# A change to a kernel

A Trainium2 kernel in raw Bass. Each change is traced through the code before it is run; then its result is given, and at the end why.

## The inputs

From the reference program:

~~~python
D_MODEL = 1024
BATCH = 1
SEQ = 256
DEPTH = 2
N_META = 16
N_MIXERS = 2
N_A_LAYERS = (DEPTH + 1) // 2
N_B_LAYERS = DEPTH // 2
DA_HEADS = 8
DA_HEAD_DIM = D_MODEL // (2 * DA_HEADS)
DA_V_DIM = 2 * DA_HEAD_DIM
Q_BLOCK = 128
SUBLN_EPS = 1e-5
RW_HEAD_DIM = 64
RW_HEADS = D_MODEL // RW_HEAD_DIM
RW_DECAY_LORA = 64
RW_AAA_LORA = 64
RW_GATE_LORA = 160
RW_N_MIX = 6
RW_LNX_EPS = 64e-5
D_FF = 2816
N_EXPERTS = 8
TOP_K = 2
D_FF_EXPERT = 3584
LN_EPS = 1e-5
DEEPNORM_ALPHA = (2.0 * DEPTH) ** 0.25
DEEPNORM_BETA = (8.0 * DEPTH) ** -0.25
N_EVEN = (DEPTH + 1) // 2
N_ODD = DEPTH // 2
MLA_HEADS = 8
MLA_Q_RANK = 384
MLA_KV_RANK = 256
MLA_NOPE = 64
MLA_ROPE = 32
MLA_V = 64
MLA_QK = MLA_NOPE + MLA_ROPE
RET_HEADS = 8
RET_DK = 64
RET_DV = 64
RET_CHUNK = 128
RET_DECAY_BASE = 5.0
GLA_HEADS = 4
GLA_DK = 128
GLA_DV = 256
GLA_GATE_RANK = 16
GLA_TAU = 16.0
GLA_CHUNK = 64
CONV_W = 3
ROPE_THETA = 10000.0
EPS = 1e-6
EVEN_OUT = MLA_HEADS * MLA_V + RET_HEADS * RET_DV
def setup_inputs(seed=0):
    out = dict(first_inputs(seed))
    for name, value in second_inputs(seed + 1).items():
        if name != "x":
            out[name + "_2"] = value
    return out
def setup_inputs(seed=0):
    import zlib
    import numpy as np
    out = dict(_drawn_inputs(seed))
    spreads = {}
    factors = {'attn_lam_k2': 5.596,
     'attn_subln_g': 2.674,
     'rw_k_k': 3.286,
     'rw_lnx_g': 3.473,
     'rw_lnx_b': 3.015,
     'mla_q_norm_2': 8.0,
     'mla_kv_norm_2': 8.0,
     'mla_q_head_norm_2': 8.0,
     'mla_k_head_norm_2': 8.0,
     'ret_out_norm_2': 18.808,
     'mix_norm_odd_2': 2.926,
     'gla_b_gate_fwd_2': 3.871,
     'gla_b_gate_bwd_2': 3.927,
     'gla_out_norm_2': 19.209,
     'ffn_conv_b_2': 13.97,
     'ffn_norm_2': 8.0}
    for name, (base, spread) in spreads.items():
        noise = np.random.default_rng([zlib.crc32(name.encode()), seed]).standard_normal(out[name].shape)
        drawn = base * np.exp(spread * noise) if base else spread * noise
        out[name] = __import__('jax').numpy.asarray(drawn.astype(out[name].dtype))
    for name, factor in factors.items():
        out[name] = (out[name] * factor).astype(out[name].dtype)
    return out
~~~

## The kernel

This version passes the check below. Parts that the changes do not touch are left out, as marked.

~~~python
import numpy as np
import concourse.bass as bass
from concourse import mybir
from contextlib import ExitStack, nullcontext
D, T0, T1, C = 1024, 272, 256, 56
FF, FE, NE = 2816, 3584, 8
ALPHA = float(4.0 ** 0.25)
LAM_INIT = 0.8 - 0.6 * float(np.exp(0.0))
BW = 3072
RING = 3
SLOTS = 2
PIECE = 1024
# ... lines 13 to 113 left out
        p.append((n, 8, fm(lambda inp, n=n: inp[f"rw_{n}"][0])))
# ... lines 115 to 134 left out
    at, out = 0, {}
    for name, n, _ in items:
# ... lines 137 to 140 left out
    at, n = columns(items)
# ... lines 142 to 146 left out
def consts():
    f = np.float32
    p = np.arange(128)
    e8 = np.arange(8)
    def full(n):
        return lambda _: np.full((128, 128), 1.0 / n, f)
    blk = ((p[:, None] // 64) == (p[None, :] // 64)).astype(f)
    i64, j64 = np.arange(64)[None, :], (p % 64)[:, None]
    c = [("ident", 128, lambda _: np.eye(128, dtype=f)),
         ("o1024", 128, full(1024)), ("o128", 128, full(128)), ("o256", 128, full(256)), ("o384", 128, full(384)),
         ("blk", 128, lambda _: blk), ("blk64", 128, lambda _: blk / f(64)),
         ("gm0", 64, lambda _: (j64 <= i64).astype(f)), ("gm1", 64, lambda _: (j64 > i64).astype(f))]
# ... lines 159 to 164 stand in the diff
def distances():
    q = np.arange(384).reshape(3, 128).T
    negd = -np.abs(q[:, :, None] - np.arange(T0)[None, None, :]).astype(np.float32)
    return [("negd", 3 * T0, lambda _: negd.reshape(128, -1))]
def relatives():
    j2 = np.arange(256).reshape(2, 128).T
    rel = (np.arange(256)[None, None, :] - j2[:, :, None]).astype(np.float32)
    return [("relp", 512, lambda _: np.maximum(rel, 0).reshape(128, -1)),
            ("reln", 512, lambda _: np.maximum(-rel, 0).reshape(128, -1))]
def scan_consts():
    f = np.float32
    s, t = (np.arange(128) % 64)[:, None], np.arange(64)[None, :]
    c = [("gm0", 2 * C, lambda _: np.concatenate([s < t[:, 0:C], s <= t[:, 0:C]], axis=1).astype(f)),
         ("gm1", 2 * C, lambda _: np.concatenate([s > t[:, 0:C], s >= t[:, 0:C]], axis=1).astype(f)),
         ("id2", 64, lambda _: (s == t).astype(f))]
    for lv in range(6):
        def level(a, b, lv=lv):
            return ((a >> (lv + 1)) == (b >> (lv + 1))) & (((a >> lv) & 1) == 0) & (((b >> lv) & 1) == 1)
        c.append((f"lu{lv}", 64, lambda _, level=level: level(s, t).astype(f)))
        c.append((f"ld{lv}", 64, lambda _, level=level: level(t, s).astype(f)))
# ... lines 185 to 188 left out
    for n, a in (("begin0", at0), ("begin1", at1)):
        c.append((n, T0, lambda _, a=a: np.broadcast_to(a[None], (128, T0))))
    c.append(("w2", D, lambda inp: np.reshape(inp["rw_w2"][0], (128, D))))
    c.append(("a2", D, lambda inp: np.reshape(inp["rw_a2"][0], (128, D))))
    return c
def moe_consts():
    p = np.arange(128)
    f = np.float32
    return [("iota", 128, lambda _: np.broadcast_to(p.astype(f)[None], (128, 128))),
            ("lt", 128, lambda _: (p[:, None] < p[None, :]).astype(f)),
# ... lines 199 to 206 stand in the diff
    def __init__(self, sem):
        self.sem, self.n, self.at = sem, 0, {}
    def on(self, *key):
        self.n += 1
        if key:
            assert self.at.setdefault(key, self.n) == self.n, key
        return self.sem, 1
    def mark(self, *key):
        assert self.at.setdefault(key, self.n) == self.n, key
    def now(self):
        return self.sem, self.n
# ... lines 218 to 223 left out
    def wait_ge(self, *events):
        for sem, v in events:
            if v > self.past.get(id(sem), 0):
                self.eng.wait_ge(sem, v)
                self.past[id(sem)] = v
# ... lines 229 to 244 left out
        self.at, self.gone = {}, {}
# ... lines 246 to 248 left out
    def take(self, key, n=1):
        b = self.turn
        if b % n or b + n > 8:
            b = -(-b // n) * n % 8
        self.turn = (b + n) % 8
        free = [ev for k in self.held[b:b + n] if k is not None for ev in self.gone.get(k, ())]
        self.held[b:b + n] = [key] * n
        self.at[key] = b
        return b, free
# ... lines 258 to 260 left out
def split_plan(blocks):
    flat = [(t, bi, x) for bi, (b, _) in enumerate(blocks) for t, x in b]
    high, low, slot, before = {}, {}, {}, {}
    at = {"next": 0, "piece": 0, "low": None, "ahead": True}
    held = [None] * SLOTS
    def low_part(turn):
        if at["low"]:
            low.setdefault(turn, []).append(at["low"])
            at["low"] = None
# ... lines 270 to 309 left out
def build(nc, x_d, ws_d, par_d, con_d, dis_d, scn_d, rel_d, ow_d, moe_d, pos_d, out_d):
    fp32, i32, u32, f32r = mybir.dt.float32, mybir.dt.int32, mybir.dt.uint32, mybir.dt.float32r
    ALU, ACT, AX = mybir.AluOpType, mybir.ActivationFunctionType, mybir.AxisListType
    MUL, ADD, SUB, MAXO = ALU.mult, ALU.add, ALU.subtract, ALU.max
    ctx = ExitStack()
    with ctx:
# ... lines 316 to 322 left out
        par_t, con_t, pos_t = sb("par", [128, np_]), sb("con", [128, nc_]), sb("pos", [128, 8], i32)
        flag_t = sb("flag", [128, 8], i32)[:, 0:1]
        xt = sb("xt", [128, 8 * T0])
        AB = 8 * T0
        XW = AB + 112
        NL = 2 * SLOTS * BW + 4 * XW
# ... lines 329 to 334 left out
        scan_t = sb("scan_t", [128, NL])
# ... lines 336 to 346 left out
        ps_t = ctx.enter_context(nc.psum_tensor("ps", [128, 8, 512], fp32))
        PS = ps_t[:, :, :]
        def par(n):
            return par_t[:, pc[n][0]:pc[n][0] + pc[n][1]]
        def con(n):
            return con_t[:, cc[n][0]:cc[n][0] + cc[n][1]]
        def cut(t, off, *shape):
            n = int(np.prod(shape))
            assert off + n <= t.shape[1], (off, shape, t.shape)
            v = t[:, off:off + n]
            if len(shape) == 2:
                v = v.rearrange("p (a b) -> p a b", a=shape[0])
            if len(shape) == 3:
                v = v.rearrange("p (a b c) -> p a b c", a=shape[0], b=shape[1])
            return v
        def at(off, *shape):
            return cut(arena, off, *shape)
        def bc(v, *shape):
            return v.broadcast_to([v.shape[0], *shape])
        def f32(v):
            return v.bitcast(fp32)
        pe, dv, ac, po = (Signal(sem(f"s_{n}_done")) for n in ("pe", "dve", "act", "pool"))
        s_in = {n: sem(f"s_in_{n}") for n in ("x", "par", "con", "pos", "dis", "scn", "rel", "ow", "moe")}
        IN_X, IN_PAR, IN_CON, IN_POS, IN_DIS, IN_SCN, IN_REL, IN_OW, IN_MOE = (
# ... lines 371 to 376 left out
        psum = Banks()
        every = [pe, dv, ac, po, *few_of, *many_of]
        def bar(*key):
            return [s[key] for s in (pe, dv, ac, po)]
# ... lines 381 to 383 left out
        for n, (t, _, _) in enumerate(flat):
# ... lines 385 to 397 left out
        def split_low(w, e, turn, *free):
            for bi, p in low_at.get(turn, ()):
                if p != 2:
                    c, s = piece_of(bi, p), slot_of[bi]
                    w.wait_ge(ac["high", bi, p], *slot_free(bi), *free)
                    e.tensor_tensor(sl[s][:, c], ring[:, bi % RING, c], f32(sh[s][:, c]), SUB).then_inc(*dv.on("low", bi, p))
        def split_low_pool(w, e, turn, *free):
            for bi, p in low_at.get(turn, ()):
                if p == 2:
                    c, s = piece_of(bi, p), slot_of[bi]
                    w.wait_ge(ac["high", bi, p], *slot_free(bi), *free)
                    e.tensor_tensor(sl[s][:, c], ring[:, bi % RING, c], f32(sh[s][:, c]), SUB).then_inc(*po.on("low", bi, p))
# ... lines 410 to 426 left out
        def high_part(e, x, k, src):
            n = src.shape[1]
            e.activation(x.h[:, k:k + n, :], src, ACT.Copy).then_inc(*ac.on("high", x.name, k))
        def low_part(w, e, x, k, src):
            n = src.shape[1]
            w.wait_ge(ac["high", x.name, k], dv.now())
            e.tensor_tensor(x.l[:, k:k + n, :], src, f32(x.h[:, k:k + n, :]), SUB).then_inc(*dv.on("low", x.name, k))
# ... lines 434 to 470 left out
        def colsum_pe(w, e, key, mat, src, n, T, *begin):
            b, free = psum.take(key)
            w.wait_ge(*free, IN_CON, *begin)
            for k in range(n):
                last = e.matmul(PS[:, b, 0:T], con(mat), src[:, k, :], start=k == 0, stop=k == n - 1)
            last.then_inc(*pe.on(*key))
        def layer_norm_pe(w, e, key, src, tmp, T, *begin):
# ... lines 478 to 480 left out
            for k in range(8):
                w.wait_ge(ac[key, "square", k])
                last = e.matmul(PS[:, b, 0:T], con("o1024"), tmp[:, k, :], start=k == 0, stop=k == 7)
            last.then_inc(*pe.on(key, "var"))
        def layer_norm_dve(w, e, key, src, dst, small, T, g, x):
            b = psum[key, "mean"]
            for k in range(8):
                w.wait_ge(pe[key, "mean"], dv.now())
                e.tensor_tensor(src[:, k, :], src[:, k, :], PS[:, b, 0:T], SUB).then_inc(*dv.on(key, "centred", k))
            psum.gone[key, "mean"] = [dv.now()]
            b = psum[key, "var"]
            w.wait_ge(pe[key, "var"], dv.now())
            e.tensor_scalar(small, PS[:, b, 0:T], 1e-5, None, ADD).then_inc(*dv.on(key, "eps"))
            psum.gone[key, "var"] = [dv.now()]
            w.wait_ge(ac[key, "root"])
            e.reciprocal(small, small).then_inc(*dv.on())
            w.wait_ge(IN_PAR)
            for k in range(8):
                w.wait_ge(dv.now())
                e.scalar_tensor_tensor(out=src[:, k, :], in0=src[:, k, :], scalar=par(g)[:, k:k + 1], in1=small, op0=MUL, op1=MUL).then_inc(
# ... lines 501 to 503 left out
        def layer_norm_act(w, e, key, src, dst, tmp, small, bb, x, *free):
            for k in range(8):
                w.wait_ge(dv[key, "centred", k])
                e.activation(tmp[:, k, :], src[:, k, :], ACT.Square).then_inc(*ac.on(key, "square", k))
            w.wait_ge(dv[key, "eps"])
            e.activation(small, small, ACT.Sqrt).then_inc(*ac.on(key, "root"))
            for k in range(8):
                w.wait_ge(dv[key, "scaled", k])
                e.activation(dst[:, k, :], src[:, k, :], ACT.Identity, bias=par(bb)[:, k:k + 1]).then_inc(*ac.on(key, "out", k))
# ... lines 513 to 515 left out
        def rms_norm_pe(w, e, key, tmp, n, T, mat):
            b, free = psum.take((key, "var"))
            w.wait_ge(*free, IN_CON)
            for k in range(n):
                w.wait_ge(ac[key, "square", k])
# ... lines 521 to 536 left out
            e.tensor_scalar(small, PS[:, b, 0:T], 1e-6, None, ADD).then_inc(*dv.on(key, "eps"))
# ... lines 538 to 547 left out
        def staged(n, stages):
            for step in range(n + stages - 1):
                for j in range(stages - 1, -1, -1):
                    if 0 <= step - j < n:
                        yield j, step - j
# ... lines 553 to 615 left out
        def attention_dve(w, e):
# ... lines 617 to 677 left out
            e.tensor_scalar(lam[:, 6:7], par("subln"), 1.0 - LAM_INIT, None, MUL).then_inc(*dv.on())
            for j, h in staged(8, 4):
                if j == 1:
                    w.wait_ge(pe["sub", h], dv.now())
                    e.tensor_scalar(Qa[:, h, :], PS[:, psum["sub", h], 0:T0], 1e-5, None, ADD).then_inc(*dv.on("sub eps", h))
                    psum.gone["sub", h] = [dv.now()]
                if j == 2:
                    w.wait_ge(ac["sub root", h], dv.now())
                    e.reciprocal(Qa[:, h, :], Qa[:, h, :]).then_inc(*dv.on())
# ... lines 687 to 699 left out
        def attention_act(w, e):
# ... lines 701 to 747 left out
            for j, h in staged(8, 4):
                if j == 0:
                    w.wait_ge(ac["values", h], pe["scores", 23])
                    e.activation(Qa[:, h, :], Oa[:, h, :], ACT.Square).then_inc(*ac.on("sub squares", h))
                if j == 1:
                    w.wait_ge(dv["sub eps", h])
                    e.activation(Qa[:, h, :], Qa[:, h, :], ACT.Sqrt).then_inc(*ac.on("sub root", h))
# ... lines 755 to 775 left out
        def hidden_pool(w, e, H, f, src, ready):
            w.wait_ge(ready, ac["hidden", H.name, f])
            e.tensor_tensor(H.l[:, f, :], src, f32(H.h[:, f, :]), SUB).then_inc(*po.on("hidden", H.name, f))
# ... lines 779 to 788 left out
        def ffn_act(w, e):
            w.wait_ge(*bar("attention"))
            for n, i in enumerate(tiles["ffn_gu"]):
                f, s = n // 2, f_sg[n // 2 % 2]
                split_high(w, e, i)
                if n % 2 == 0:
                    w.wait_ge(pe["ffn_gu", n], *([po["hidden", "ffn", f - 2]] if f > 1 else []))
                    e.activation(s[:, 0, :], PS[:, psum["ffn_gu", n], 0:T0], ACT.Sigmoid).then_inc(*ac.on("ffn sigmoid", f))
# ... lines 797 to 822 left out
        def ffn_pool(w, e):
            w.wait_ge(*bar("attention"))
# ... lines 825 to 832 left out
        Rr, Kr, KK, Vr, Yb = (at(i * AB, 8, T0) for i in range(5))
        DP = Yb
        hid_o = 5 * AB
        HW, HA, HG, HG2 = (at(hid_o + i * T0, T0) for i in range(4))
        tail_o = hid_o + 4 * T0
# ... lines 838 to 852 left out
        def project_dve(w, e):
            w.wait_ge(*bar("ffn"))
            e.tensor_scalar(DP[:, :, 0:1], X[:, :, 0:1], -1.0, None, MUL).then_inc(*dv.on())
            e.tensor_tensor(DP[:, :, 1:T0], X[:, :, 0:T0 - 1], X[:, :, 1:T0], SUB).then_inc(*dv.on())
            def step(m, k):
                if k:
                    low_part(w, e, x_mix[m], k - 1, XS[:, (k - 1) % 4, None, :])
                if k < 8:
                    v = XS[:, k % 4, :]
                    before = ac["high", f"mix{m}", k - 4] if k > 3 else ac["high", f"mix{m - 1}", k + 4] if m else None
                    w.wait_ge(dv.now(), IN_PAR, *([before] if before else []))
                    e.scalar_tensor_tensor(out=v, in0=DP[:, k, :], scalar=par(f"mu0{m}")[:, k:k + 1], in1=X[:, k, :], op0=MUL, op1=ADD).then_inc(*dv.on())
                    w.wait_ge(dv.now(), po["next difference"])
                    e.scalar_tensor_tensor(out=v, in0=DN[:, k, :], scalar=par(f"mu1{m}")[:, k:k + 1], in1=v, op0=MUL, op1=ADD).then_inc(*dv.on("mixed", m, k))
# ... lines 867 to 883 left out
            for j, k in staged(8, 3):
                if j == 0:
                    w.wait_ge(ac["rkv1", 7])
                    e.tensor_scalar(KK[:, k, :], Kr[:, k, :], par("k_k")[:, k:k + 1], None, MUL).then_inc(*dv.on("kk", k))
                if j == 2:
                    w.wait_ge(ac["kk root", k])
                    e.tensor_scalar(nrm[:, k, :], nrm[:, k, :], 1e-12, None, MAXO).then_inc(*dv.on())
                    w.wait_ge(dv.now())
                    e.reciprocal(nrm[:, k, :], nrm[:, k, :]).then_inc(*dv.on())
                    w.wait_ge(dv.now())
                    e.tensor_tensor(KK[:, k, :], KK[:, k, :], nrm[:, k, :], MUL).then_inc(*dv.on())
            dv.mark("project")
        def project_act(w, e):
            w.wait_ge(*bar("ffn"))
# ... lines 898 to 918 left out
            e.activation(HW, PS[:, psum["lw", 0], 0:T0], ACT.Tanh).then_inc(*ac.on())
# ... lines 920 to 924 left out
            e.activation(HA, PS[:, psum["la", 0], 0:T0], ACT.Copy).then_inc(*ac.on())
            psum.gone["la", 0] = [ac.now()]
            for n, i in enumerate(tiles["lg"]):
# ... lines 928 to 930 left out
                e.activation((HG, HG2[0:32])[n], PS[0:r, psum["lg", n], 0:T0], ACT.Sigmoid).then_inc(*ac.on())
                psum.gone["lg", n] = [ac.now()]
            for j, k in staged(8, 3):
                if j == 0:
                    w.wait_ge(dv["kk", k])
                    e.activation(nrm[:, k, :], KK[:, k, :], ACT.Square).then_inc(*ac.on("kk square", k))
                if j == 1:
                    w.wait_ge(pe["kk", k])
                    e.activation(nrm[:, k, :], PS[:, psum["kk", k], 0:T0], ACT.Sqrt).then_inc(*ac.on("kk root", k))
                    psum.gone["kk", k] = [ac.now()]
            ac.mark("project")
        def project_pool(w, e):
            w.wait_ge(*bar("ffn"))
            e.tensor_scalar(DN[:, :, T0 - 1:T0], X[:, :, T0 - 1:T0], -1.0, None, MUL).then_inc(*po.on())
            e.tensor_tensor(DN[:, :, 0:T0 - 1], X[:, :, 1:T0], X[:, :, 0:T0 - 1], SUB).then_inc(*po.on("next difference"))
# ... lines 946 to 953 left out
        def sn(name):
            return scn[:, sc[name][0]:sc[name][0] + sc[name][1]]
        ka_rest = cut(scan_t, 8 * 8 * T0 + ns, 8)
        ring_flat = ring[:, :, :].rearrange("p a b -> p (a b)")
        class Direction:
            def __init__(self, n, t, o):
# ... lines 960 to 973 left out
                self.mask = sn(f"gm{n}")
                self.x_level, self.y_level = ("lu", "ld") if n == 0 else ("ld", "lu")
                self.x_side, self.y_side = (1, 0) if n == 0 else (0, 1)
        dirs = [Direction(0, ring_flat, 0), Direction(1, arena, tail_o)]
# ... lines 978 to 984 left out
            return v.rearrange("q i (b s m) -> q i b s m", s=2, m=m)[:, :, :, s, :]
        def halves(v, lv):
            return v.rearrange("q (i b m) -> q i b m", i=8, m=2 ** lv)
        def level_mask(name, lv, s):
            m = side(sn(f"{name}{lv}").bitcast(u32), lv, s)
            return m[:, None, :, :].broadcast_to([128, 8, 32 // 2 ** lv, 2 ** lv])
# ... lines 991 to 1000 stand in the diff
            return c < 3 if n == 0 else c > 2
        def scan_pe(w, e):
            w.wait_ge(*bar("project"), IN_SCN)
            def steps(n):
                d = dirs[n]
                for hf in range(2):
                    for name, src in (("w2", HW), ("a2", HA)):
                        for i in range(4):
# ... lines 1009 to 1011 left out
                            e.matmul(PS[:, b, 0:T0], sn(name)[64 * n:64 * n + 64, c:c + 128], src[64 * n:64 * n + 64, :], start=True, stop=True).then_inc(
                                *pe.on(name, n, hf, i))
                        yield
                    yield
                w.wait_ge(dv["prepared", n, 1], IN_CON)
                for ci, c in enumerate(d.order):
# ... lines 1018 to 1082 left out
                    by, free = psum.take(("y", *u))
                    w.wait_ge(*free)
                    for i, p in HEADS:
                        e.matmul(PS[own(p), by, C * i:C * i + cn], d.Vt[own(p, cn), i, :], d.G[own(p, cn), 1, i, C:C + cn], start=i == 0, stop=False)
                    if ci:
                        for i, p in HEADS:
                            e.matmul(PS[own(p), by, C * i:C * i + cn], d.S[own(p), i, :], d.AR[own(p), 1, i, cs], start=False, stop=False)
                    yield
                    if ci < NC - 1:
# ... lines 1092 to 1095 left out
                        w.wait_ge(ac["N", *u])
                        for i, p in HEADS:
                            last = e.matmul(PS[own(p), b, 64 * i:64 * i + 64], d.BKt[own(p, cn), 0, i, :], d.N[own(p, cn), i, :], start=False, stop=i == 7)
                        last.then_inc(*pe.on("S", *u))
                        yield
                    w.wait_ge(ac["N", *u])
                    for i, p in HEADS:
# ... lines 1103 to 1109 stand in the diff
            w.wait_ge(*bar("project"))
            def steps(n):
                d = dirs[n]
                for hf in range(2):
                    d0 = slice(4 * hf, 4 * hf + 4)
                    t1, t2, cum = d.t1[hf], d.t2[hf], d.AR[:, 0, d0, :]
                    for name, dst, bias in (("w2", t1, f"w0{n}"), ("a2", t2, f"a0{n}")):
                        for i in range(4):
                            w.wait_ge(pe[name, n, hf, i])
                            e.activation(dst[:, i, :], PS[:, psum[name, n, hf, i], 0:T0], ACT.Sigmoid, bias=par(bias)[:, 4 * hf + i:4 * hf + i + 1]).then_inc(
                                *ac.on("sigmoid", name, n, hf, i))
                            psum.gone[name, n, hf, i] = [ac.now()]
                        if name == "a2":
                            w.wait_ge(ac.now(), dv["k_a rest"])
                            for i in range(4):
                                k = 4 * hf + i
                                e.activation(d.BK[:, 1, k, :], t2[:, i, :], ACT.Identity, scale=par("k_a")[:, k:k + 1], bias=ka_rest[:, k:k + 1]).then_inc(*ac.on())
                            ac.mark("key factors", n, hf)
                        yield
                    w.wait_ge(dv["cumulated", n, hf])
                    e.activation(d.AR[:, 1, d0, :], cum, ACT.Exp, scale=lam_w).then_inc(*ac.on("decay", n, hf))
                    w.wait_ge(po["keys", n, hf])
                    e.activation(t2, cum, ACT.Exp, scale=-lam_w).then_inc(*ac.on("inverse decay", n, hf))
                    w.wait_ge(dv["shifted", n, hf])
                    e.activation(t1, t1, ACT.Exp, scale=lam_w).then_inc(*ac.on("decay before", n, hf))
                    yield
                for ci, c in enumerate(d.order):
# ... lines 1137 to 1147 left out
                    yield
                    for lv in range(1, 6):
# ... lines 1150 to 1152 left out
                        yield
                        yield
# ... lines 1155 to 1157 left out
                    yield
                    w.wait_ge(pe["N", *u])
                    e.activation(d.N, eights(psum["N", *u]), ACT.Copy).then_inc(*ac.on("N", *u))
                    psum.gone["N", *u] = [ac.now()]
                    yield
                    if ci < NC - 1:
                        yield
                    if y_first(n, c):
                        w.wait_ge(pe["y", *u])
# ... lines 1167 to 1173 stand in the diff
            e.tensor_scalar(ka_rest, par("k_a"), -1.0, 1.0, MUL, ADD).then_inc(*dv.on("k_a rest"))
            def steps(n):
                d = dirs[n]
                for hf in range(2):
                    d0 = slice(4 * hf, 4 * hf + 4)
                    kk, r = KK[:, d0, :], Rr[:, d0, :]
                    t1, t2 = d.t1[hf], d.t2[hf]
                    A, R, B, K = d.AR[:, 0, d0, :], d.AR[:, 1, d0, :], d.BK[:, 0, d0, :], d.BK[:, 1, d0, :]
                    for i in range(4):
# ... lines 1183 to 1186 left out
                        e.tensor_tensor_scan(cum, sn(f"begin{n}"), ld, 0.0, MUL, ADD).then_inc(*dv.on())
                    dv.mark("cumulated", n, hf)
                    w.wait_ge(dv.now())
                    e.tensor_tensor(t1, A, t1, SUB).then_inc(*dv.on("shifted", n, hf))
                    yield
                    yield
# ... lines 1193 to 1206 left out
                    e.scalar_tensor_tensor(out=A, in0=kk, scalar=-1.0, in1=t1, op0=MUL, op1=MUL).then_inc(*dv.on("prepared", n, hf))
                    yield
                for ci, c in enumerate(d.order):
# ... lines 1210 to 1235 left out
                    yield
                    yield
                    if ci < NC - 1:
# ... lines 1239 to 1245 left out
                            e.tensor_tensor(d.S, d.S, decay, MUL).then_inc(*dv.on("S", *u))
                        else:
                            e.tensor_tensor(d.S, eights(b), decay, MUL).then_inc(*dv.on("S", *u))
                            psum.gone["S", *u] = [dv.now()]
                        yield
                    if not y_first(n, c):
                        b = psum["y", *u]
                        w.wait_ge(pe["y", *u], ac["y", c])
                        y = Yb[:, :, c0:c0 + cn]
# ... lines 1255 to 1261 stand in the diff
            def steps(n):
                d = dirs[n]
                for hf in range(2):
                    d0 = slice(4 * hf, 4 * hf + 4)
                    B, K = d.BK[:, 0, d0, :], d.BK[:, 1, d0, :]
                    yield
                    w.wait_ge(ac["sigmoid", "a2", n, hf, 3])
                    e.tensor_tensor(B, KK[:, d0, :], d.t2[hf], MUL).then_inc(*po.on())
                    w.wait_ge(ac["key factors", n, hf])
                    e.tensor_tensor(K, K, Kr[:, d0, :], MUL).then_inc(*po.on("keys", n, hf))
                    yield
                    yield
                for ci in range(NC):
                    u = (n, ci)
                    w.wait_ge(*([pe["N", n, ci - 1]] if ci else [dv["prepared", n, 1]]))
                    for v in (d.X, d.Y):
                        e.tensor_copy(v, sn("id2")[:, None, :].broadcast_to([128, 8, 64])).then_inc(*po.on())
                    po.mark("identity", *u)
# ... lines 1280 to 1332 stand in the diff
            ac.mark("out")
# ... lines 1334 to 1370 stand in the diff
                e.scalar_tensor_tensor(out=Rr[:, n, :], in0=X[:, n, :], scalar=ALPHA, in1=PS[:, psum["rw_o", n], 0:T0], op0=MUL, op1=ADD).then_inc(*dv.on())
                psum.gone["rw_o", n] = [dv.now()]
            dv.mark("rw_o")
            layer_norm_dve(w, e, "ln10", Rr, X, at(2 * AB, T0), T0, "ln_g10", None)
            dv.mark("out")
        def out_pool(w, e):
# ... lines 1377 to 1389 stand in the diff
        T = T1
        XA = 8 * T
        Xm = X[:, :, 16:T0]
        SP2 = [(0, 128), (128, 128)]
        NF = FE // 128
        NU = NE * NF
# ... lines 1396 to 1398 left out
        def take(*shape):
            nonlocal moe_o
            v = cut(moe_ar, moe_o, *shape)
            moe_o += int(np.prod(shape))
            return v
        m_con = take(nm)
        iota, before, ones = (m_con[:, mc[n][0]:mc[n][0] + 128] for n in ("iota", "lt", "ones"))
        YA = take(2, 1024)
        lg, gt, s8 = take(2, 8), take(2, 8), take(2, 8)
        gq, g2 = take(2, 8, 8), take(2, 8, 8)
# ... lines 1409 to 1446 left out
        def router_pe(w, e):
            w.wait_ge(*bar("out"))
            _, bi, x0 = flat[i_router]
# ... lines 1450 to 1463 left out
            for j in range(2):
# ... lines 1465 to 1468 left out
                last.then_inc(*pe.on("by token", j))
            b, free = psum.take(("gathered",), 2)
            w.wait_ge(*free, dv["chosen"], po["by token", 1])
# ... lines 1472 to 1483 left out
        def router_dve(w, e):
            w.wait_ge(*bar("out"))
            for j in range(2):
                w.wait_ge(pe["logits", j])
                e.tensor_tensor(lg[:, j, :], PS[:, psum["logits", j], 0:8], par("b_router"), ADD).then_inc(*dv.on())
# ... lines 1489 to 1492 left out
            e.tensor_tensor(lg, lg, bc(s1[:, 0:2, None], 2, 8), SUB).then_inc(*dv.on("logits less max"))
# ... lines 1494 to 1496 left out
            e.reciprocal(s1[:, 2:4], s1[:, 0:2]).then_inc(*dv.on())
            w.wait_ge(dv.now())
            e.tensor_tensor(lg, lg, bc(s1[:, 2:4, None], 2, 8), MUL).then_inc(*dv.on())
            w.wait_ge(dv.now())
            for j in range(2):
# ... lines 1502 to 1504 left out
                e.tensor_tensor(g2[:, j], pj, pe_, ALU.is_equal).then_inc(*dv.on())
                w.wait_ge(dv.now(), IN_CON)
                e.tensor_tensor(g2[:, j], g2[:, j], con("before").rearrange("p (e j) -> p e j", e=8), MUL).then_inc(*dv.on())
                w.wait_ge(dv.now())
                e.tensor_tensor(gq[:, j], gq[:, j], g2[:, j], ADD).then_inc(*dv.on())
# ... lines 1510 to 1518 left out
            e.reciprocal(s1[:, 2:4], s1[:, 0:2]).then_inc(*dv.on())
            w.wait_ge(dv.now())
            e.tensor_tensor(gt, gt, bc(s1[:, 2:4, None], 2, 8), MUL).then_inc(*dv.on("gates"))
# ... lines 1522 to 1535 left out
            e.tensor_tensor(routed(0)[1], PS[:, b:b + 2, :], f32(routed(0)[0]), SUB).then_inc(*dv.on("gathered low"))
            psum.gone["gathered",] = [dv.now()]
            dv.mark("router")
        def router_act(w, e):
# ... lines 1540 to 1544 left out
            for j in range(2):
                src = PS[:, psum["by token", j]:psum["by token", j] + 2, :]
                w.wait_ge(pe["by token", j], pe["after", "rw_o"])
                e.activation(by_token(xh, j).rearrange("p (n c) -> p n c", n=2), src, ACT.Copy).then_inc(*ac.on())
                e.activation(XT[:, j, :].rearrange("p (n c) -> p n c", n=2), src, ACT.Copy).then_inc(*ac.on("by token", j))
# ... lines 1550 to 1553 left out
        def router_pool(w, e):
            w.wait_ge(*bar("out"))
            e.dma_start(m_con, moe_d).then_inc(s_in["moe"], 16)
            for i, (a, z) in enumerate(SLICES):
                w.wait_ge(ac["moe high", i])
                e.tensor_tensor(sl[0][:, a:z], raw(0)[:, a:z], f32(sh[0][:, a:z]), SUB).then_inc(s_fp if i == 2 else s_fd, 1)
            for j in range(2):
                w.wait_ge(ac["by token", j])
                e.tensor_tensor(by_token(xl, j), XT[:, j, :], f32(by_token(xh, j)), SUB).then_inc(*po.on("by token", j))
# ... lines 1563 to 1623 left out
        def few_act(w, e):
# ... lines 1625 to 1640 left out
            def kept(x):
                w.wait_ge(pf["down", NF * (x + 1) - 1], af["choice turned", x], *([pf["scattered", x - 1, 1]] if x else []))
                e.activation(OE[0].rearrange("p (n c) -> p n c", n=2), PS[:, 4:6, :], ACT.Identity, scale=gate_of[x % 2]).then_inc(*af.on("kept", x))
            for u in range(NU + 1):
# ... lines 1645 to 1653 left out
                if u < NU:
                    w.wait_ge(pf["up", u, 1], *([vf["product", u - 2]] if u > 1 else []))
                    e.activation(sg_few[u % 2][:, 0, :], PS[:, u % 2, 0:128], ACT.Sigmoid).then_inc(*af.on("sigmoid", u))
# ... lines 1657 to 1662 left out
        def few_dve(w, e):
# ... lines 1664 to 1667 left out
            def gather(x):
                h, l = routed(x)
                w.wait_ge(af["x high", x])
                e.tensor_tensor(l, PS[:, 6:8, :], f32(h), SUB).then_inc(*vf.on("x low", x))
            def low(u, i):
                if u < NU:
# ... lines 1674 to 1676 left out
                    e.tensor_tensor(l, raw(u)[:, a:z], f32(h), SUB).then_inc(s_fd if i < 2 else s_fp, 1)
            def kept(x):
                w.wait_ge(af["kept", x])
                v = [t.rearrange("p (n c) -> p n c", n=2) for t in OE]
                e.scalar_tensor_tensor(out=v[1], in0=PS[:, 4:6, :], scalar=gate_of[x % 2], in1=f32(v[0]), op0=MUL, op1=SUB).then_inc(*vf.on("kept", x))
# ... lines 1682 to 1690 left out
            for u in range(NU + 1):
# ... lines 1692 to 1695 left out
                if u:
                    w.wait_ge(af["hidden", u - 1])
                    e.tensor_tensor(H_moe.l[:, (u - 1) % 3, 0:128], PS[:, 2, 128 * ((u - 1) % 2):128 * ((u - 1) % 2) + 128],
                                    f32(H_moe.h[:, (u - 1) % 3, 0:128]), SUB).then_inc(*vf.on("hidden", u - 1))
# ... lines 1700 to 2629 left out
                    e.tensor_tensor(RGo, RGo, gate_sg, MUL).then_inc(*po.on("gate"))
# ... lines 2631 to 2730 left out
        def _(e):
            pe_program(Lane(e), e)
        @block.vector
        def _(e):
            dve_program(Lane(e), e)
        @block.scalar
        def _(e):
            act_program(Lane(e), e)
        @block.gpsimd
        def _(e):
            pool_program(Lane(e), e)
        @block.sync
        def _(e):
            sp_program(Lane(e), e)
def host_inputs(inp):
    inp = {k: np.asarray(v) for k, v in inp.items()}
# ... lines 2747 to 2766 left out
~~~

## The check

Each version is built for the chip and then run in the instruction-level simulator with its race detector on. The run must end, and the outputs must be finite and agree with the reference within bounds. A version can fail by a data race, a semaphore race, a deadlock, NaN or inf, wrong values, a read of memory that it has not written, or a refusal by the build. The simulator fills memory that was never written with NaN and refuses most reads of bytes that still belong to an earlier tile.

## Change 1, to the kernel above

~~~diff
--- before.py
+++ after.py
@@ -159,6 +159,9 @@
     for h in (16, 32):
         inv = (f(10000.0) ** (-np.arange(h, dtype=f) / f(h))).astype(f)
         c.append((f"inv{h}", h, lambda _, inv=inv: np.broadcast_to(inv[None], (128, len(inv)))))
+    c.append(("centre", 128, lambda _: (np.eye(128) - blk / 64).astype(f)))
+    head_of = (np.arange(30)[None, :] - 14 == p[:, None] // 64).astype(f)
+    c.append(("heads64", 30, lambda _: head_of / f(64)))
     c.append(("s256", 7, lambda _: np.broadcast_to(((np.arange(7) == 3) / f(256)).astype(f)[None], (128, 7))))
     c.append(("before", 64, lambda _: np.broadcast_to((e8[None, :] < e8[:, None]).astype(f).reshape(1, 64), (128, 64))))
     return c
@@ -199,8 +202,7 @@
             ("ones", 128, lambda _: np.ones((128, 128), f))]
 def out_weights():
     return [("g2", D, lambda inp: inp["rw_g2"][0, 0:128]),
-            ("g2b", D, lambda inp: inp["rw_g2"][0, 128:160]),
-            ("a2", D, lambda inp: np.reshape(inp["rw_a2"][0], (128, D)))]
+            ("g2b", D, lambda inp: inp["rw_g2"][0, 128:160])]
 SETS = {"dis_d": distances, "scn_d": scan_consts, "rel_d": relatives, "ow_d": out_weights, "moe_d": moe_consts}
 class Signal:
     known = False
@@ -991,10 +993,15 @@
         def eights(b, n=64):
             return PS[:, b, 0:8 * n].rearrange("q (i t) -> q i t", i=8)
         PREPARE = 6
-        def streams(steps):
+        VV, va1 = KK, HW
+        def streams(steps, bonus):
             runs = [steps(n) for n in range(2)]
             for _ in range(PREPARE):
                 next(runs[0])
+            for _ in range(PREPARE + 2):
+                for g in runs:
+                    next(g)
+            runs.append(bonus())
             while runs:
                 runs = [g for g in runs if next(g, "end") != "end"]
         def y_first(n, c):
@@ -1103,7 +1110,19 @@
                         last = e.matmul(PS[own(p), by, C * i:C * i + cn], d.N[own(p, cn), i, :], d.G[own(p, cn), 0, i, C:C + cn], start=False, stop=i == 7)
                     last.then_inc(*pe.on("y", *u))
                     yield
-            streams(steps)
+            def bonus():
+                for k in range(8):
+                    for n in range(2):
+                        b, free = psum.take(("out a", n, k))
+                        w.wait_ge(*free)
+                        e.matmul(PS[:, b, 0:T0], sn("a2")[64 * n:64 * n + 64, 128 * k:128 * k + 128], HA[64 * n:64 * n + 64, :], start=True, stop=True).then_inc(
+                            *pe.on("out a", n, k))
+                    yield
+                    yield
+                    yield
+                    colsum_pe(w, e, ("quad", k), "blk", VV[:, k:k + 1, :], 1, T0, dv["quad", k])
+                    yield
+            streams(steps, bonus)
             pe.mark("scan")
         lam_w = -float(np.exp(-0.5))
         def scan_act(w, e):
@@ -1167,7 +1186,15 @@
                         e.activation(Yb[:, :, c0:c0 + cn], eights(psum["y", *u], C)[:, :, 0:cn], ACT.Copy).then_inc(*ac.on("y", c))
                         psum.gone["y", *u] = [ac.now()]
                     yield
-            streams(steps)
+            def bonus():
+                for k in range(8):
+                    for n, v in ((0, VV[:, k, :]), (1, va1)):
+                        w.wait_ge(pe["out a", n, k], dv["prepared", 1, 1], *([po["out b", k - 1]] if n and k else []))
+                        e.activation(v, PS[:, psum["out a", n, k], 0:T0], ACT.Sigmoid, bias=par(f"a0{n}")[:, k:k + 1]).then_inc(*ac.on("out a", n, k))
+                        psum.gone["out a", n, k] = [ac.now()]
+                    for _ in range(4):
+                        yield
+            streams(steps, bonus)
             ac.mark("scan")
         def scan_dve(w, e):
             w.wait_ge(*bar("project"), IN_SCN, IN_PAR)
@@ -1255,7 +1282,21 @@
                         e.tensor_tensor(y, y, eights(b, C)[:, :, 0:cn], ADD).then_inc(*dv.on())
                         psum.gone["y", *u] = [dv.now()]
                     yield
-            streams(steps)
+            def bonus():
+                for k in range(8):
+                    va = VV[:, k, :]
+                    yield
+                    yield
+                    w.wait_ge(po["out a", k])
+                    e.scalar_tensor_tensor(out=va, in0=va, scalar=2.0, in1=Kr[:, k, :], op0=ADD, op1=MUL).then_inc(*dv.on())
+                    w.wait_ge(dv.now())
+                    e.scalar_tensor_tensor(out=va, in0=va, scalar=par("r_k")[:, k:k + 1], in1=Rr[:, k, :], op0=MUL, op1=MUL).then_inc(*dv.on("quad", k))
+                    yield
+                    yield
+                    w.wait_ge(pe["quad", k], dv.now())
+                    e.tensor_tensor(va, PS[:, psum["quad", k], 0:T0], Vr[:, k, :], MUL).then_inc(*dv.on("bonus", k))
+                    psum.gone["quad", k] = [dv.now()]
+            streams(steps, bonus)
             dv.mark("scan")
         def scan_pool(w, e):
             w.wait_ge(*bar("project"), IN_SCN)
@@ -1280,53 +1321,61 @@
                     for _ in range(16 if ci < NC - 1 else 15):
                         yield
                     yield
-            streams(steps)
+            def bonus():
+                for k in range(8):
+                    yield
+                    va = VV[:, k, :]
+                    w.wait_ge(ac["out a", 1, k])
+                    e.tensor_tensor(va, va, va1, ADD).then_inc(*po.on("out b", k))
+                    w.wait_ge(po.now())
+                    e.tensor_scalar(va, va, -2.0, par("k_a")[:, k:k + 1], ADD, MUL).then_inc(*po.on("out a", k))
+                    for _ in range(3):
+                        yield
+            streams(steps, bonus)
             po.mark("scan")
         oc, nw = columns(out_weights())
         ow = at(tail_o, nw)
-        VB, VV = at(tail_o + nw, 3, T0), at(tail_o + nw + 3 * T0, 3, T0)
-        SM, VA = (cut(scan_t, 2 * SLOTS * BW + i * XW, 8, T0) for i in (1, 3))
+        rs = at(tail_o + nw, T0)
+        YG, SQ = (cut(scan_t, 2 * SLOTS * BW + i * XW, 8, T0) for i in (1, 3))
         x_ro = Parts("rwkv out", 0, 8, T0, 1)
         def wo(name, k):
             return ow[:, oc[name][0] + 128 * k:oc[name][0] + 128 * k + 128]
         def out_pe(w, e):
-            w.wait_ge(*bar("scan"), IN_OW)
-            for j, k in staged(8, 5):
-                if j == 0:
-                    colsum_pe(w, e, ("y mean", k), "blk64", Yb[:, k:k + 1, :], 1, T0)
-                    for n in range(2):
-                        b, free = psum.take(("out a", n, k))
-                        w.wait_ge(*free)
-                        e.matmul(PS[:, b, 0:T0], wo("a2", k)[64 * n:64 * n + 64, :], HA[64 * n:64 * n + 64, :], start=True, stop=True).then_inc(*pe.on("out a", n, k))
-                if j == 1:
-                    colsum_pe(w, e, ("y var", k), "blk64", SM[:, k:k + 1, :], 1, T0, ac["y square", k])
-                    colsum_pe(w, e, ("quad", k), "blk", VA[:, k:k + 1, :], 1, T0, dv["quad", k])
-                if j == 3:
-                    b, free = psum.take(("gate", k))
-                    w.wait_ge(*free)
-                    e.matmul(PS[:, b, 0:T0], wo("g2", k), HG, start=True, stop=False)
-                    e.matmul(PS[:, b, 0:T0], wo("g2b", k)[0:32, :], HG2[0:32, :], start=False, stop=True).then_inc(*pe.on("gate", k))
+            w.wait_ge(*bar("scan"))
+            for k in range(8):
+                b, free = psum.take(("centred", k))
+                w.wait_ge(*free, IN_CON)
+                e.matmul(PS[:, b, 0:T0], con("centre"), Yb[:, k, :], start=True, stop=True).then_inc(*pe.on("centred", k))
+            b, free = psum.take(("y var",))
+            w.wait_ge(*free)
+            for k in range(8):
+                w.wait_ge(ac["y square", k])
+                last = e.matmul(PS[0:16, b, 0:T0], con("heads64")[:, 14 - 2 * k:30 - 2 * k], SQ[:, k, :], start=k == 0, stop=k == 7)
+            last.then_inc(*pe.on("y var"))
+            for k in range(8):
+                b, free = psum.take(("gate", k))
+                w.wait_ge(*free, IN_OW)
+                e.matmul(PS[:, b, 0:T0], wo("g2", k), HG, start=True, stop=False)
+                e.matmul(PS[:, b, 0:T0], wo("g2b", k)[0:32, :], HG2[0:32, :], start=False, stop=True).then_inc(*pe.on("gate", k))
+                b, free = psum.take(("y scale", k))
+                w.wait_ge(*free, dv["y scales"])
+                for p in range(2):
+                    last = e.matmul(PS[64 * p:64 * p + 64, b, 0:T0], bc(con("ident")[0:16, 2 * k + p:2 * k + p + 1], 64), rs[0:16, :], start=True, stop=True)
+                last.then_inc(*pe.on("y scale", k))
             linear_pe(w, e, "rw_o", x_ro, T0)
             layer_norm_pe(w, e, "ln10", Rr, Kr, T0, dv["rw_o"])
             pe.mark("out")
         def out_act(w, e):
             w.wait_ge(*bar("scan"))
             split_high(w, e, "rwkv out")
-            for j, k in staged(8, 5):
-                if j == 0:
-                    for n, v in ((0, VA[:, k, :]), (1, VB[:, k % 3, :])):
-                        w.wait_ge(pe["out a", n, k], *([po["out b", k - 3]] if n and k > 2 else []))
-                        e.activation(v, PS[:, psum["out a", n, k], 0:T0], ACT.Sigmoid, bias=par(f"a0{n}")[:, k:k + 1]).then_inc(*ac.on("out a", n, k))
-                        psum.gone["out a", n, k] = [ac.now()]
-                if j == 1:
-                    w.wait_ge(dv["y centred", k])
-                    e.activation(SM[:, k, :], Yb[:, k, :], ACT.Square).then_inc(*ac.on("y square", k))
-                if j == 2:
-                    w.wait_ge(dv["y eps", k])
-                    e.activation(SM[:, k, :], SM[:, k, :], ACT.Sqrt).then_inc(*ac.on("y root", k))
-                if j == 4:
-                    w.wait_ge(dv["gated", k])
-                    high_part(e, x_ro, k, Yb[:, k:k + 1, :])
+            for k in range(8):
+                w.wait_ge(pe["centred", k])
+                e.activation(SQ[:, k, :], PS[:, psum["centred", k], 0:T0], ACT.Square).then_inc(*ac.on("y square", k))
+            w.wait_ge(dv["y eps"])
+            e.activation(rs[0:16, :], rs[0:16, :], ACT.Sqrt).then_inc(*ac.on("y root"))
+            for k in range(8):
+                w.wait_ge(dv["gated", k])
+                high_part(e, x_ro, k, Yb[:, k:k + 1, :])
             for i in tiles["rw_o"]:
                 split_high(w, e, i)
             layer_norm_act(w, e, "ln10", Rr, X, Kr, at(2 * AB, T0), "ln_b10", None)
@@ -1334,37 +1383,28 @@
         def out_dve(w, e):
             w.wait_ge(*bar("scan"))
             split_low(w, e, "rwkv out")
-            for j, k in staged(8, 5):
-                y, va = Yb[:, k, :], VA[:, k, :]
-                if j == 1:
-                    w.wait_ge(pe["y mean", k])
-                    e.tensor_tensor(y, y, PS[:, psum["y mean", k], 0:T0], SUB).then_inc(*dv.on("y centred", k))
-                    psum.gone["y mean", k] = [dv.now()]
-                    w.wait_ge(po["out a", k])
-                    e.scalar_tensor_tensor(out=va, in0=va, scalar=2.0, in1=Kr[:, k, :], op0=ADD, op1=MUL).then_inc(*dv.on())
-                    w.wait_ge(dv.now())
-                    e.scalar_tensor_tensor(out=va, in0=va, scalar=par("r_k")[:, k:k + 1], in1=Rr[:, k, :], op0=MUL, op1=MUL).then_inc(*dv.on("quad", k))
-                if j == 2:
-                    w.wait_ge(pe["y var", k])
-                    e.tensor_scalar(SM[:, k, :], PS[:, psum["y var", k], 0:T0], 64e-5, None, ADD).then_inc(*dv.on("y eps", k))
-                    psum.gone["y var", k] = [dv.now()]
-                    w.wait_ge(pe["quad", k])
-                    e.tensor_tensor(VV[:, k % 3, :], PS[:, psum["quad", k], 0:T0], Vr[:, k, :], MUL).then_inc(*dv.on())
-                    psum.gone["quad", k] = [dv.now()]
-                if j == 3:
-                    w.wait_ge(ac["y root", k])
-                    e.reciprocal(SM[:, k, :], SM[:, k, :]).then_inc(*dv.on())
-                    w.wait_ge(dv.now())
-                    e.tensor_tensor(y, y, SM[:, k, :], MUL).then_inc(*dv.on())
-                    w.wait_ge(dv.now())
-                    e.tensor_scalar(y, y, par("lnx_g")[:, k:k + 1], par("lnx_b")[:, k:k + 1], MUL, ADD).then_inc(*dv.on())
-                    w.wait_ge(dv.now())
-                    e.tensor_tensor(y, y, VV[:, k % 3, :], ADD).then_inc(*dv.on("out sum", k))
-                    w.wait_ge(dv.now(), pe["gate", k])
-                    e.tensor_tensor(y, y, PS[:, psum["gate", k], 0:T0], MUL).then_inc(*dv.on("gated", k))
-                    psum.gone["gate", k] = [dv.now()]
-                if j == 4:
-                    low_part(w, e, x_ro, k, Yb[:, k:k + 1, :])
+            for k in range(8):
+                w.wait_ge(pe["centred", k], IN_PAR)
+                e.tensor_scalar(YG[:, k, :], PS[:, psum["centred", k], 0:T0], par("lnx_g")[:, k:k + 1], None, MUL).then_inc(*dv.on("y by g", k))
+                psum.gone["centred", k] = [dv.now(), ac["y square", k]]
+            w.wait_ge(pe["y var"])
+            e.tensor_scalar(rs[0:16, :], PS[0:16, psum["y var",], 0:T0], 64e-5, None, ADD).then_inc(*dv.on("y eps"))
+            psum.gone["y var",] = [dv.now()]
+            w.wait_ge(ac["y root"])
+            e.reciprocal(rs[0:16, :], rs[0:16, :]).then_inc(*dv.on("y scales"))
+            for k in range(8):
+                y, yg = Yb[:, k, :], YG[:, k, :]
+                w.wait_ge(pe["y scale", k], dv.now())
+                e.tensor_tensor(yg, yg, PS[:, psum["y scale", k], 0:T0], MUL).then_inc(*dv.on())
+                psum.gone["y scale", k] = [dv.now()]
+                w.wait_ge(dv.now())
+                e.scalar_tensor_tensor(out=y, in0=yg, scalar=par("lnx_b")[:, k:k + 1], in1=VV[:, k, :], op0=ADD, op1=ADD).then_inc(*dv.on())
+                w.wait_ge(dv.now(), pe["gate", k])
+                e.tensor_tensor(y, y, PS[:, psum["gate", k], 0:T0], MUL).then_inc(*dv.on("gated", k))
+                psum.gone["gate", k] = [dv.now()]
+                if k:
+                    low_part(w, e, x_ro, k - 1, Yb[:, k - 1:k, :])
+            low_part(w, e, x_ro, 7, Yb[:, 7:8, :])
             for n, i in enumerate(tiles["rw_o"]):
                 split_low(w, e, i)
                 w.wait_ge(pe["rw_o", n])
@@ -1377,13 +1417,6 @@
             w.wait_ge(*bar("scan"))
             e.dma_start(ow, ow_d).then_inc(s_in["ow"], 16)
             split_low_pool(w, e, "rwkv out")
-            for j, k in staged(8, 5):
-                if j == 1:
-                    va = VA[:, k, :]
-                    w.wait_ge(ac["out a", 1, k])
-                    e.tensor_tensor(va, va, VB[:, k % 3, :], ADD).then_inc(*po.on("out b", k))
-                    w.wait_ge(po.now())
-                    e.tensor_scalar(va, va, -2.0, par("k_a")[:, k:k + 1], ADD, MUL).then_inc(*po.on("out a", k))
             for i in tiles["rw_o"]:
                 split_low_pool(w, e, i)
             po.mark("out")
~~~

### Trace

1. Hunks in order.
- consts: adds `centre` (128 columns) and `heads64` (30 columns) to con.
- out_weights: drops `a2`, so nw falls to 2048.
- streams: `VV, va1 = KK, HW`; 8 more rounds for both directions, then a `bonus()` generator is appended.
- scan_pe, scan_act, scan_dve, scan_pool: each gains a bonus with keys "out a", "quad", "out b", "bonus". PSUM keys are ("out a", n, k) and ("quad", k).
- out buffers: `rs` at tail_o + nw; YG and SQ take the scan_t places of SM and VA.
- out_pe, out_act, out_dve: new centring, one 16-row variance, broadcast of the scales, gating.
- out_pool: loses the bonus work.

2. Constants. `head_of` puts a one at column 14 + p//64. The slice `[14 - 2k:30 - 2k]` has 16 columns, and its column m is one where m = 2k + p//64. For k=0 the slice is 14:30 with rows 0 and 1; for k=3 it is 8:24 with rows 6 and 7; for k=7 it is 0:16 with rows 14 and 15. All stay inside 30 columns. `centre` is symmetric, so `lhsT.T @ rhs` gives y minus its 64-row mean. Values are right.

3. Does the generator start line up across engines? The printed prepare part of PE, ACT and Pool has 3 yields per hf, hence 6 in all. DVE shows two yields after "shifted" and one after "prepared", with lines between them left out. At the bonus start direction 1 has run 8 rounds and direction 0 has run 14, so `dv["prepared", 1, 1]` is already issued in DVE's stream. No generator ends that early, because the chunks are far longer.

4. Bonus rounds, counted from its start. PE: out a matmuls in round 4k, quad in 4k+3. ACT: both sigmoids in 4k. Pool: one yield, then work in 4k+1. DVE: two yields, then quad input in 4k+2; the product in 4k+4, ahead of the next k's first yield.
- k=0: PE 0, ACT 0, Pool 1, DVE 2, PE 3, DVE 4.
- k=3: 12, 12, 13, 14, 15, 16.
- k=7: 28, 28, 29, 30, 31, 32.
ACT's `po["out b", k - 1]` comes from round 4k-3. Every wait points to an earlier round or to the same round of the same generator. The bonus makes no cycle by itself.

5. Can the bank rotation make a cycle? The bonus takes two banks in round 4k, freed by ACT in that round, and one in 4k+3, freed by DVE in 4k+4. The long holder printed is ("y", *u): taken, one yield, the S work, one yield, then the last y matmul and its evacuation. Its bank recurs only after the turn has gone all the way round the 8 banks. Own S plus up to three bonus takes leave room for a few takes by the other direction. The level loop's takes are left out, so the exact distance cannot be counted; a residual deadlock risk remains.

6. Is KK still read when ACT writes VV? KK is read by Pool (`KK[:, d0, :], d.t2[hf], MUL`) and by DVE's "prepared". ACT waits for `dv["prepared", 1, 1]`. "Prepared" consumes t1 after the "decay before" Exp, and ACT issues that after `w.wait_ge(po["keys", n, hf])`. The exact wait of DVE on it is among lines left out, but t1 is the operand. Pool's read is then behind "keys", and direction 0's reads precede in the same queues.

7. HW as va1: PE reads HW only for "w2"; those results feed the t1 chain before "prepared". For k ≥ 1 the write waits for `po["out b", k - 1]`, which closes Pool's read of the previous value. HA is only read. `sn("a2")` lies in scn, loaded under IN_SCN, with the same reshape of rw_a2 as the removed copy; scan_pe already uses it.

8. Bonus arithmetic: (a0 + a1 - 2)·k_a, then (+2)·Kr, then r_k·Rr, then the block sum times Vr. This equals the removed chain. DVE waits `dv.now()` between its two steps, Pool waits `po.now()`, and the overwrite of va waits for `pe["quad", k]`, so PE's read is finished. Pool touches SBUF only, as the Trainium skill's PSUM page requires.

9. out phase, PE. Eight centred takes use eight banks; "y var" then takes the ninth turn and waits for its old holder's `gone`, which names both DVE's and ACT's reads. Neither of those waits for "y var". The variance group runs with start at k=0 and stop at k=7, with no other matmul between, into rows 0 to 15 and 272 columns (1088 bytes, under 2 KiB). Gate and y scale then use two banks per k; DVE frees both per k without waiting for a later PE write.

10. The scale matmul: ident column 2k+p on rows 0:16, broadcast to 64 columns, gives rs row 2k+p on 64 output partitions. Rows 0 to 15 are the heads, matching step 2. Outputs start at partitions 0 and 64, each a legal column tile. The two `start=True` writes touch different quadrants, so neither clears the other's bits. A step of 0 on the stationary operand fits the operand form; the Trainium skill names no bar to it.

11. rs: written by DVE at "y eps", rooted by ACT after `dv["y eps"]`, inverted after `ac["y root"]`, read by PE after `dv["y scales"]`. Only rows 0:16 are ever touched. It begins after ow's 2048 columns, so the DMA does not hit it. SQ is written before PE's `ac["y square", k]`; YG is guarded by `dv.now()`. Yb is overwritten only after `pe["y scale", k]`, which lies behind every centred matmul in PE order.

12. Is there a bank conflict on centred? ACT's Square and DVE's `tensor_scalar` both wait only for `pe["centred", k]`, so they may read one bank together. The PSUM page says two engines reading one bank × quadrant collide on the chip, reads against reads included. Whether the check counts two reads is the question. Both are reads, so no bytes differ by order in a simulator. The passing few_act and few_dve split bank 2 into two halves by `(u - 1) % 2`, a double buffer inside one bank that is of use only if accesses to different halves may overlap; that points away from strict bank exclusion, though the ordering waits there are left out. The hazard stays open, as a possible B.

13. Removed waits: IN_OW moves from the start of out_pe to the gate, its only remaining user. IN_CON is waited for at centred. The old "y mean" and "y root" per-k waits go with their blocks, and no printed reader of them remains.

14. Weighing. Values, index ranges and orders close. Two risks remain: the concurrent ACT and DVE reads of a centred bank (step 12), and the bank rotation during the scan (step 5). The riskiest new access is ACT's write of VV over KK, closed by `dv["prepared", 1, 1]`. The forecast is a pass, with a bank conflict as the next likeliest result.

Verdict before the run: it passes the check (chance of passing: 63 in 100).

### Result

The version failed with a data race.

~~~text
PsumBankConflict: PSUM bank conflict (core 0): DVE READ(ps) and the earlier Activation READ(ps) both use PSUM bank 4, partitions 0-31, and nothing orders them: the earlier instruction is Activation instruction #624 and engine DVE is only synchronized with Activation instructions through #622.
Prior Instruction I-46342 : ACT Activation wait:S[s_pe_done]>=474 out=[dt.float32@scan_t_set+19152:[[21440, 128], [1, 272]]] in=[dt.float32@ps_set+2048:[[4096, 128], [1, 272]], 0, 1, 0] func=ActivationFunctionType.Square  update:S[s_act_done]++1
Current Instruction I-38365 : DVE TensorScalarPtr wait:S[s_pe_done]>=474 out=[dt.float32@scan_t_set+14576:[[21440, 128], [1, 272]]] in=[dt.float32@ps_set+2048:[[4096, 128], [1, 272]], dt.float32@par_set+473:[[938, 128], [1, 1]]] op0=AluOpType.mult reverse0=False op1=AluOpType.bypass reverse1=False apply_transpose=False is_tensor_scalar_addr=False is_scalar_tensor_tensor=False is_tensor_tensor_scan=False negate_second_output=False  update:S[s_dve_done]++1
  Fi
~~~

## Trying a fix

Step 12: ACT's "y square" and DVE's "y by g" both read `centred` 0. #624 writes SQ at 12288 + 3·2288 = 19152, DVE YG at 14576; both wait only for PE 474, bank 4 is 2048/512. DVE must also wait for `ac["y square", k]`.

~~~diff
--- before.py
+++ after.py
@@ -1385,5 +1385,5 @@
             split_low(w, e, "rwkv out")
             for k in range(8):
-                w.wait_ge(pe["centred", k], IN_PAR)
+                w.wait_ge(pe["centred", k], ac["y square", k], IN_PAR)
                 e.tensor_scalar(YG[:, k, :], PS[:, psum["centred", k], 0:T0], par("lnx_g")[:, k:k + 1], None, MUL).then_inc(*dv.on("y by g", k))
                 psum.gone["centred", k] = [dv.now(), ac["y square", k]]
~~~

Each centred bank is now read by ACT first and by DVE after, so the eight pairs are ordered. ACT's squares wait only for PE's centred results, whose eight banks need no release from this DVE loop, so no cycle arises. The new PSUM reads of the bonus have one engine each. No space changes. A later fault in the variance, scale or gate part, hidden so far, is the main risk; a pass is expected. Chance of passing: 84 in 100.

The patched version passed the check.

The run confirms that ordering DVE's read of each centred bank after ACT's Square removes the conflict, and that no second fault showed in that simulator run; the patched version was not run on a chip. The patch cures the fault. It gives up only the freedom of the multiply for one `k` to start before the Square for that `k` has finished, and keeps the new centring. The opposite order, with ACT's Square waiting for `dv["y by g", k]`, would also order the pair.

## Why change 1 failed

The deciding rule is in the Trainium skill's PSUM page, which step 12 cites: two engines may not use one bank and quadrant unordered, reads included. The page measured ScalarE and VectorE reads colliding on trn2, with error 1004 and mostly wrong data. On a chip the results would be harmed if the reads overlap.

Before the change only DVE read the "y mean" bank. ACT squared `Yb` in SBUF, after `dv["y centred", k]`.

The trace in hindsight. Step 12 found the exact pair and the page's rule, then discounted it: "that points away from strict bank exclusion". It assumed that `few_dve` reading halves of bank 2 implies overlapping access, though the printed line there waits for `af["hidden", u - 1]`.

The printed code gave the step no support. DVE's `kept` waits for `af["kept", x]` before reading `PS[:, 4:6, :]`, which ACT also reads. `gather` waits for `af["x high", x]`. In `kept` this orders a second reader after the first, though DVE needs ACT's `OE[0]` there anyway; ACT's side of `gather` is not printed. The skill's "reads against reads included" should have decided the step. The step's remark that "no bytes differ by order in a simulator" was no argument either, since the message shows the checker testing bank use. Step 14 repeated the mistake by ranking this below a pass.

Step 5's possible deadlock over banks is left unproved. The patch does not touch the scan, and the patched version passed, so no deadlock arose in that simulator run.

To carry over. When a change lets two different engines use one PSUM bank in the same 32-partition quadrant, reads included and whatever the columns, check that some wait orders one access after the other. For two readers of one matmul result, a shared wait on the matmul does not order them, and freeing the bank after both does not either.
